# A change to a kernel

A Trainium2 kernel in Tile for eight cores. Each change is traced through the code before it is run; then its result is given, and at the end why.

## The inputs

From the reference program:

~~~python
D_MODEL = 1024
BATCH = 1
SEQ = 1024
DEPTH = 1
HEAD_DIM = 64
ATTN_HEADS = 8
ATTN_KV_HEADS = 2
ATTN_GROUP = ATTN_HEADS // ATTN_KV_HEADS
WINDOW = 128
ATTN_WIDTH = ATTN_HEADS * HEAD_DIM
ATTN_KV_WIDTH = ATTN_KV_HEADS * HEAD_DIM
RET_HEADS = 4
RET_HEAD_DIM = 128
RET_WIDTH = RET_HEADS * RET_HEAD_DIM
RET_CHUNK = 128
PEER_HEADS = 8
PEER_N_KEYS = 128
PEER_N_EXPERTS = PEER_N_KEYS * PEER_N_KEYS
PEER_QUERY_DIM = 256
PEER_HALF_DIM = PEER_QUERY_DIM // 2
PEER_TOPK = 16
PEER_BLOCK = 128
DEEPNORM_ALPHA = (2 * DEPTH) ** 0.25
DEEPNORM_BETA = (8 * DEPTH) ** -0.25
LN_EPS = 1e-5
GN_EPS = 1e-5
IN_SPLITS = (ATTN_WIDTH, ATTN_KV_WIDTH, ATTN_KV_WIDTH, RET_WIDTH, RET_WIDTH, RET_WIDTH, RET_WIDTH, D_MODEL, D_MODEL)
IN_WIDTH = sum(IN_SPLITS)
V_COLUMN_GROUPS = (2, 5)
kernel_name = "hybrid_swa_retention_peer_deepnorm"
_drawn_inputs = setup_float32
def setup_float32(seed: int = 0) -> dict:
    key = jax.random.key(0)
    ks = jax.random.split(key, 16)
    f32 = jnp.float32
    def normal(k, shape, scale):
        return jax.random.normal(k, shape, f32) * scale
    col_scale = np.concatenate([np.full((w,), DEEPNORM_BETA if i in V_COLUMN_GROUPS else 1.0, np.float32)
                                for i, w in enumerate(IN_SPLITS)])
    return {
        "x": normal(ks[0], (BATCH, SEQ, D_MODEL), 1.0),
        "w_in": normal(ks[1], (DEPTH, D_MODEL, IN_WIDTH), D_MODEL ** -0.5) * jnp.asarray(col_scale),
        "attn_sinks": normal(ks[2], (DEPTH, ATTN_HEADS), 0.5),
        "ret_gn_gain": 1.0 + normal(ks[3], (DEPTH, RET_WIDTH), 0.02),
        "w_attn_branch": normal(ks[4], (DEPTH, ATTN_WIDTH, D_MODEL), DEEPNORM_BETA * ATTN_WIDTH ** -0.5),
        "w_ret_branch": normal(ks[5], (DEPTH, RET_WIDTH, D_MODEL), DEEPNORM_BETA * RET_WIDTH ** -0.5),
        "w_out": normal(ks[6], (DEPTH, D_MODEL, D_MODEL), DEEPNORM_BETA * D_MODEL ** -0.5),
        "ln_mix_gain": 1.0 + normal(ks[7], (DEPTH, D_MODEL), 0.02),
        "ln_mix_bias": normal(ks[8], (DEPTH, D_MODEL), 0.02),
        "w_peer_query": normal(ks[9], (DEPTH, D_MODEL, PEER_HEADS * PEER_QUERY_DIM), D_MODEL ** -0.5),
        "peer_sub_keys": normal(ks[10], (DEPTH, 2, PEER_N_KEYS, PEER_HALF_DIM), PEER_HALF_DIM ** -0.5),
        "peer_down": normal(ks[11], (DEPTH, PEER_N_EXPERTS, D_MODEL), D_MODEL ** -0.5),
        "peer_up": normal(ks[12], (DEPTH, PEER_N_EXPERTS, D_MODEL), DEEPNORM_BETA),
        "ln_ffn_gain": 1.0 + normal(ks[13], (DEPTH, D_MODEL), 0.02),
        "ln_ffn_bias": normal(ks[14], (DEPTH, D_MODEL), 0.02),
    }
def setup_float32(seed=0):
    import zlib
    import numpy as np
    out = dict(_drawn_inputs(seed))
    spreads = {}
    factors = {'attn_sinks': 4.683, 'ret_gn_gain': 5.16, 'ln_ffn_gain': 2.741, 'ln_ffn_bias': 2.873}
    for name, (base, spread) in spreads.items():
        noise = np.random.default_rng([zlib.crc32(name.encode()), seed]).standard_normal(out[name].shape)
        drawn = base * np.exp(spread * noise) if base else spread * noise
        out[name] = __import__('jax').numpy.asarray(drawn.astype(out[name].dtype))
    for name, factor in factors.items():
        out[name] = (out[name] * factor).astype(out[name].dtype)
    return out
def setup_inputs():
    return {k: jnp.asarray(v).astype(jnp.bfloat16) for k, v in setup_float32(0).items()}
~~~

## The kernel

This version passes the check below. Parts that the changes do not touch are left out, as marked.

~~~python
import contextlib
import ml_dtypes
import numpy as np
import concourse.bass as bass
import concourse.tile as tile
from concourse import mybir
AF = mybir.ActivationFunctionType
ALU = mybir.AluOpType
AX = mybir.AxisListType
BF = mybir.dt.bfloat16
FH = mybir.dt.float16
F32 = mybir.dt.float32
U32 = mybir.dt.uint32
GRP = [list(range(8))]
ALPHA = 2.0 ** 0.25
EPS = 1e-5
def input_shard_spec():
    return {}
def _tables():
    h = np.arange(4, dtype=np.float64)
    lg = np.log1p(-(2.0 ** (-5.0 - h)))
    pos = np.arange(128, dtype=np.float64)
# ... lines 23 to 46 left out
def kernel(tc, ins, outs):
# ... lines 48 to 61 left out
    NH = 3
    NS = 2
    NC = 8 - NH
    ND = 8 - NS
# ... lines 66 to 69 left out
    V, S, G, T, D = nc.vector, nc.scalar, nc.gpsimd, nc.tensor, nc.sync
    with tc.sbuf_pool(name="c", bufs=1) as gp, \
         tc.tile_pool(name="dr", bufs=1, space=bass.MemoryType.DRAM) as dp, \
         tc.psum_pool(name="pq", bufs=1) as pq, \
         tc.manual_schedule(), contextlib.ExitStack() as es:
        es1 = contextlib.ExitStack()
        cp = es1.enter_context(tc.sbuf_pool(name="p1", bufs=1))
        def ps(dt=F32, shape=(128, 512)):
            return pq.tile(list(shape), dt, name="ps", tag="ps", bufs=7)
        ident = gp.tile([128, 128], BF, name="ident")
        xall = cp.tile([128, 8, 1024], BF, name="xall", tag="w16")
# ... lines 81 to 84 left out
        winA = cp.tile([128, 8, 352], BF, name="winA", tag="winA")
# ... lines 86 to 89 left out
        xp = cp.tile([128, 1024], BF, name="xp", tag="xp")
        D.dma_start(out=xp[:], in_=x_d[0, bass.ds(prev * 128, 128), :])
        wkv = cp.tile([128, 8, 256], BF, name="wkv", tag="wkv")
        D.dma_start(out=wkv[:], in_=win[:, :, 512:768])
        winB = cp.tile([128, 8, 256], BF, name="winB", tag="wB")
        D.dma_start(out=winB[:], in_=win[:, :, bass.ds(pid * 256 + 2816, 256)])
        identh = gp.tile([128, 128], FH, name="identh")
        D.dma_start(out=identh[:], in_=t_idh[:, :])
        tab3 = cp.tile([128, 3, 512], FH, name="tab3")
        D.dma_start(out=tab3[:], in_=t_tab[:, :, :, :].rearrange("p a h t -> p a (h t)"))
        nd = cp.tile([128, 256], BF, name="nd")
        D.dma_start(out=nd[:], in_=t_nd[bass.ds(pid, 1), :, :].rearrange("a p f -> (a p) f"))
        wts = cp.tile([128, 7, 4], FH, name="wts")
        D.dma_start(out=wts[:].rearrange("p m h -> p (m h)"), in_=t_w[bass.ds(pid, 1), :, :].rearrange("a p f -> (a p) f"))
        sink = cp.tile([128, 8], BF, name="sink")
        D.dma_start(out=sink[:], in_=ins["attn_sinks"][0:1, :].to_broadcast([128, 8]))
        gng = cp.tile([128, 512], BF, name="gng")
        D.dma_start(out=gng[:], in_=ins["ret_gn_gain"][0:1, :].to_broadcast([128, 512]))
        xc = cp.tile([128, 1024], BF, name="xc")
        D.dma_start(out=xc[:], in_=x_d[0, bass.ds(pid * 128, 128), :])
        lgr = cp.tile([16, 128], BF, name="lgr")
        D.dma_start(out=lgr[0:8, :], in_=ins["ln_mix_gain"][0].rearrange("(k p) -> k p", p=128))
        D.dma_start(out=lgr[8:16, :], in_=ins["ln_mix_bias"][0].rearrange("(k p) -> k p", p=128))
        sub = cp.tile([128, 2, 128], BF, name="sub")
        D.dma_start(out=sub[:], in_=ins["peer_sub_keys"][0].rearrange("a n d -> n a d"))
        wab = cp.tile([128, 4, 1024], BF, name="wab")
        D.dma_start(out=wab[:], in_=ins["w_attn_branch"][0].rearrange("(k p) n -> p k n", p=128))
        mhalf = gp.tile([128, 8], F32, name="mhalf")
        V.memset(mhalf[:], -0.5)
        hsA = cp.tile([128, 8, 352], FH, name="hsA", tag="hsA")
        hsB = cp.tile([128, 8, 256], FH, name="hsB")
        hA = cp.tile([128, 8, 352], FH, name="hA")
        hB = cp.tile([128, 8, 256], FH, name="hB")
        ckv = cp.tile([128, 512], BF, name="ckv")
        ckva = cp.tile([128, 8, 512], BF, name="ckva", tag="ckva")
        x1T = gp.tile([128, 8, 128], FH, name="x1T")
        x1A = gp.tile([128, 8, 8, 128], FH, name="x1A", tag="x16")
        with tc.collective(replica_groups=GRP, shared_outs=[hA[:], hB[:], ckva[:], x1A[:]], sems=4) as cc:
            xT = gp.tile([128, 8, 1024], BF, name="xT", tag="xT16")
            def tx(b):
                pt = ps(BF, (128, 8, 128))
                for k in range(8):
                    T.transpose(pt[:, k, :], xall[:, b, k * 128:(k + 1) * 128], ident[:])
                V.tensor_copy(xT[:, :, b * 128:(b + 1) * 128], pt[:])
            def mm_pe(b):
                p = ps()
                for k in range(8):
                    T.matmul(p[:, :256], xT[:, k, b * 128:(b + 1) * 128], winB[:, k, :], start=(k == 0), stop=(k == 7))
                return p
            def mm_b(b, eng):
                eng(hsB[:, b, :], mm_pe(b)[:, :256])
# ... lines 141 to 153 left out
            wrb = cp.tile([128, 4, 1024], BF, name="wrb")
# ... lines 155 to 158 left out
            idS = cp.tile([128, 8, 128], BF, name="idS")
            for h in range(8):
                V.tensor_scalar(idS[:, h, :], ident[:], 2.0 ** (-(h + 1)), None, op0=ALU.mult)
            nsk = cp.tile([128, 8], F32, name="nsk")
            V.tensor_scalar(nsk[:], sink[:], -1.0, None, op0=ALU.mult)
            xpT = cp.tile([128, 8, 128], BF, name="xpT")
# ... lines 165 to 169 left out
            kaT = cp.tile([128, 256], FH, name="kaT")
            vp = cp.tile([128, 128], FH, name="vp")
# ... lines 172 to 182 left out
            lgc = cp.tile([128, 16], F32, name="lgc")
            skT = gp.tile([128, 2, 128], BF, name="skT")
# ... lines 185 to 187 left out
            qv = cp.tile([128, 4, 2, 64], FH, name="qv")
            V.tensor_copy(qv[:], fa[:, 0:512].rearrange("p (g m d) -> p m g d", g=2, m=4))
            kdec = cp.tile([128, 512], FH, name="kdec")
            V.tensor_tensor(kdec[:], fa[:, 1280:1792], tab3[:, 1, :], op=ALU.mult)
            vr = fa[:, 1792:2304]
            pt = ps(FH, (128, 8, 128))
            for m in range(4):
                T.transpose(pt[:, m, :], qv[:, m].rearrange("p g d -> p (g d)"), identh[:])
            T.transpose(pt[:, 4, :], fa[:, 512:640], identh[:])
            qaT = cp.tile([128, 4, 128], FH, name="qaT")
            S.mul(qaT[:], pt[:, 0:4, :], 0.125)
            pc = ps()
            for h in range(4):
                T.matmul(pc[:, h * 128:(h + 1) * 128], kdec[:, h * 128:(h + 1) * 128], vr[:, h * 128:(h + 1) * 128], start=True, stop=True)
            V.tensor_copy(ckv[:].rearrange("p (e h) -> p h e", h=4), pc[:].rearrange("p (h e) -> p h e", h=4))
            V.tensor_copy(kaT[:, 128:256], pt[:, 4, :])
# ... lines 204 to 206 left out
            wo = cp.tile([128, 8, 1024], BF, name="wo", tag="w16")
# ... lines 208 to 211 left out
            wqt = [gp.tile([128, 1, 2048], BF, name="wq%d" % q, tag="w4%d" % q) for q in range(4)]
            wqt += [gp.tile([128, 2, 2048], BF, name="wq%d" % q, tag="w8%d" % q) for q in range(2)]
            wq = [t[:, q, :] for t in wqt for q in range(t.shape[1])]
            def load_wq(ks):
                for k in ks:
                    D.dma_start(out=wq[k], in_=ins["w_peer_query"][0, k * 128:(k + 1) * 128, :])
# ... lines 218 to 223 left out
            qrT = cp.tile([128, 4, 128], FH, name="qrT")
            V.tensor_scalar(qrT[:], ptr[:, 0:4, :], 128.0 ** -0.5, None, op0=ALU.mult)
            krT = cp.tile([128, 4, 128], FH, name="krT")
            S.copy(krT[:], ptr[:, 4:8, :])
            fg = cp.tile([128, 512], F32, name="fg")
            G.tensor_tensor(fg[:], fa[:, 2304:2816], gng[:], op=ALU.mult)
            mx = cp.tile([128, 8], F32, name="mx")
            nmx = cp.tile([128, 8], F32, name="nmx")
            pr = cp.tile([128, 8, 256], FH, name="pr", tag="pr")
            sums = cp.tile([128, 8], F32, name="sums")
# ... lines 234 to 255 left out
            esk = cp.tile([128, 8], F32, name="esk")
            V.tensor_tensor(esk[:], nmx[:], nsk[:], op=ALU.subtract)
            S.activation(esk[:], esk[:], AF.Exp)
            tg = cp.tile([128, 512], FH, name="tg")
# ... lines 260 to 263 left out
            qrD = cp.tile([128, 4, 128], FH, name="qrD")
# ... lines 265 to 268 left out
            rP = cp.tile([128, 4, 128], FH, name="rP")
# ... lines 270 to 272 left out
            prT = cp.tile([128, 16, 128], FH, name="prT", tag="winA")
            gsil = cp.tile([128, 512], F32, name="gsil")
            pro = [ps(), ps()]
            def tr_pr(q4):
                p = ps(FH, (128, 8, 128))
                for j in range(8):
                    hd, s = (q4 * 8 + j) // 2, j % 2
                    T.transpose(p[:, j, :], pr[:, hd, s * 128:(s + 1) * 128], identh[:])
                S.copy(prT[:, q4 * 8:(q4 + 1) * 8, :], p[:])
# ... lines 282 to 285 left out
            for h in range(4):
                T.matmul(po(h), rP[:, h, :], vr[:, h * 128:(h + 1) * 128], start=True, stop=False)
                for m in range(7):
                    T.matmul(po(h), qrD[:, h, :], ckv4[:, m, :, h], start=False, stop=(m == 6))
            st = cp.tile([128, 4, 6], F32, name="st")
            mv = cp.tile([128, 4, 2], F32, name="mv")
            rstd = cp.tile([128, 4], F32, name="rstd")
            rn = cp.tile([128, 512], F32, name="rn")
            ret = cp.tile([128, 512], FH, name="ret")
# ... lines 295 to 304 left out
            rsum = cp.tile([128, 8], F32, name="rsum")
# ... lines 306 to 323 left out
            dst0 = cp.tile([128, 4, 1024], BF, name="dst0", tag="ckva")
# ... lines 325 to 327 left out
            lng = cp.tile([128, 1024], BF, name="lng")
            D.dma_start(out=lng[:], in_=ins["ln_mix_gain"][0:1, :].to_broadcast([128, 1024]))
            lnb = cp.tile([128, 1024], BF, name="lnb")
            D.dma_start(out=lnb[:], in_=ins["ln_mix_bias"][0:1, :].to_broadcast([128, 1024]))
            pos = gp.tile([128, 240], U32, name="pos")
            D.dma_start(out=pos[:], in_=t_pos[0:1, :].to_broadcast([128, 240]))
            attn = cp.tile([128, 8, 64], FH, name="attn")
            V.tensor_tensor(attn[:], pav[:].rearrange("p (h d) -> p h d", h=8),
                            rsum[:].unsqueeze(2).to_broadcast([128, 8, 64]), op=ALU.mult)
            aT = cp.tile([128, 8, 128], FH, name="aT")
            af = attn[:].rearrange("p h d -> p (h d)")
            th = cp.tile([128, 2, 1024], FH, name="th", tag="pr")
            tab = cp.tile([128, 2, 1024], FH, name="tab", tag="hsA")
            dwa = gp.tile([128, 8, 8, 128], BF, name="dwa", tag="xT16")
            dwT = [dwa[:, q] for q in range(8)]
            def trans_pe(src, tag="ps"):
                p = pq.tile([128, 8, 128], BF, name=tag, tag=tag, bufs=1 if tag == "sp" else 7)
                for k in range(8):
                    T.transpose(p[:, k, :], src[:, k * 128:(k + 1) * 128], ident[:])
                return p
            def trans(i, src, tag="ps"):
                S.copy(dwT[i], trans_pe(src, tag)[:])
            pa, pb = [ps(), ps()], [ps(), ps()]
            def branch(p, w, c0, hf):
                for c in range(4):
                    T.matmul(p[hf][:], aT[:, c0 + c, :], w[:, c, hf * 512:(hf + 1) * 512], start=(c == 0), stop=(c == 3))
# ... lines 354 to 371 left out
            mg = cp.tile([128, 1024], FH, name="mg")
            mgT = cp.tile([128, 8, 128], FH, name="mgT")
# ... lines 374 to 393 left out
            z1 = cp.tile([128, 1024], F32, name="z1", tag="wB")
            s6 = cp.tile([128, 4, 6], F32, name="s6")
# ... lines 396 to 399 left out
            m2 = cp.tile([128, 2], F32, name="m2")
            V.bn_aggr(m2[:], s6[:])
            r1 = cp.tile([128, 1], F32, name="r1")
            V.tensor_scalar(r1[:], m2[:, 1:2], EPS, None, op0=ALU.add)
            G.tensor_tensor(r1[:], r1[:], mhalf[:, 0:1], op=ALU.pow)
            nb = cp.tile([128, 1], F32, name="nb")
            V.scalar_tensor_tensor(nb[:], m2[:, 0:1], -1.0, r1[:], op0=ALU.mult, op1=ALU.mult)
            x1n = cp.tile([128, 1024], FH, name="x1n")
# ... lines 408 to 420 left out
        x1h = gp.tile([128, 1024], FH, name="x1h")
        G.tensor_tensor(x1h[:], x1n[:], lng[:], op=ALU.mult)
        G.tensor_tensor(x1h[:], x1h[:], lnb[:], op=ALU.add)
        blk = gp.tile([128, 128], F32, name="blk")
        gb2 = gp.tile([128, 2, 128], BF, name="gb2")
        sel = gp.tile([128, 24], FH, name="sel")
        x1p = gp.tile([128, 8, 128], FH, name="x1p")
        pk3 = gp.tile([128, 3, 8, 16], FH, name="pk3")
        pT = gp.tile([128, 3, 128], FH, name="pT")
        x1d = dp.tile([128, 1024], FH, name="x1d")
        qT = cp.tile([128, 16, 128], FH, name="qT", tag="wkv")
        hs_ = gp.tile([128, 16, 128], F32, name="hs_", tag="hs")
        def query(h):
            p = ps()
            for j in range(2):
                for k in range(8):
                    T.matmul(p[:, j * 128:(j + 1) * 128], wq[k][:, (h * 2 + j) * 128:(h * 2 + j + 1) * 128], x1T[:, k, :],
                             start=(k == 0), stop=(k == 7))
            S.copy(qT[:, h * 2:h * 2 + 2, :], p[:, 0:256].rearrange("p (a t) -> p a t", a=2))
        def score(h):
            p = ps()
            for j in range(2):
                T.matmul(p[:, j * 128:(j + 1) * 128], qT[:, h * 2 + j, :], skT[:, j, :], start=True, stop=True)
            V.scalar_tensor_tensor(hs_[:, h * 2:h * 2 + 2, :].bitcast(U32), p[:, 0:256].rearrange("p (a t) -> p a t", a=2).bitcast(U32),
                                   0xFFFFFF80, pos[:, 0:128].unsqueeze(1).to_broadcast([128, 2, 128]),
                                   op0=ALU.bitwise_and, op1=ALU.bitwise_or)
        hv = gp.tile([128, 16, 16], F32, name="hv")
        def top16(rows, vals):
            for r, v in zip(rows, vals):
                V.max(v[:, 0:8], r)
            for r, v in zip(rows, vals):
                V.match_replace(r, v[:, 0:8], r, -3e38)
            for r, v in zip(rows, vals):
                V.max(v[:, 8:16], r)
        def top_half(h):
            top16([hs_[:, h * 2 + u, :] for u in range(2)], [hv[:, h * 2 + u, :] for u in range(2)])
# ... lines 457 to 474 left out
        dwT += [t[:, q] for t in [gp.tile([128, 2, 8, 128], BF, name="dwT%d" % q, tag="w4%d" % q) for q in range(4)] for q in range(2)]
        es1.close()
        p2 = es.enter_context(tc.sbuf_pool(name="p2", bufs=1, reuse_waits="tile"))
        io = p2.tile([128, 128, 16], FH, name="io")
        act = p2.tile([128, 16, NC, 128], FH, name="act")
        uw = p2.tile([128, 16, 1024], BF, name="uw")
        grv = [p2.tile([128, 8, 256], FH, name="grv%d" % c) for c in range(ND)]
        yrv = [p2.tile([128, 8, 128], BF, name="yrv%d" % c, tag="yrv", bufs=ND) for c in range(ND)]
        orb = p2.tile([128, 8, 256], BF, name="orb")
        orw = [orb[(c - ND) * 64:(c - ND + 1) * 64] for c in range(ND, 8)]
        orv = [t[0:64].bitcast(BF) for t in grv] + orw
        es3 = contextlib.ExitStack()
        p3 = es3.enter_context(tc.sbuf_pool(name="p3", bufs=1, reuse_waits="tile"))
        dst = []
        def load_down(q):
            t = p3.tile([128, 2, 1024], BF, name="dst%d" % q, tag="dst", bufs=3)
            D.dma_start(out=t[:], in_=dsrc[:, bass.ds(pid * 16 + 4 + q * 2, 2), :])
            dst.append(t)
        for q in range(3):
            load_down(q)
        def down(i, mid=None):
            for hf in range(2):
                if hf and mid:
                    mid()
                p = ps()
                for k in range(8):
                    T.matmul(p[:, 0:64 * NC], dwT[i][:, k, :], x1A[:, hf * 4:(hf + 1) * 4, k, 0:16 * NC],
                             start=(k == 0), stop=(k == 7))
                S.activation(act[:, i].rearrange("p c (r t) -> p r c t", r=8)[:, hf * 4:hf * 4 + 4],
                             p[:, 0:64 * NC].rearrange("p (r c t) -> p r c t", r=4, c=NC), AF.Gelu)
        hi = p3.tile([128, 16, 16], U32, name="hi")
        cand = p3.tile([128, 8, 112], F32, name="cand")
# ... lines 507 to 523 left out
        eiA = p2.tile([128, NH, 16], U32, name="eiA")
        gcA = p2.tile([128, NH, 16], F32, name="gcA")
        eiF = p3.tile([128, NH, 16], F32, name="eiF")
        pick = p3.tile([128, 2, NH, 8, 16], FH, name="pick")
# ... lines 528 to 531 left out
        def own_head(o, p, cs):
            n = cs.stop - cs.start
            t = p3.tile([128, NH, 8, 16], F32, name="own", tag="own")
            V.tensor_tensor(t[:, cs], p[:, cs.start * 128:cs.stop * 128].rearrange("p (c h k) -> p c h k", c=n, h=8),
                            sel[:, 0:8].unsqueeze(1).unsqueeze(3).to_broadcast([128, n, 8, 16]), op=ALU.mult)
            r = o if o is gcA else eiF
            V.tensor_reduce(r[:, cs], t[:, cs].rearrange("p c h k -> p c k h"), axis=AX.X, op=ALU.add)
            if r is eiF:
                V.tensor_copy(o[:, cs], r[:, cs])
        def pick_index():
            p = ps()
            for c in range(NH):
                for a in range(2):
                    T.matmul(p[:, c * 128:(c + 1) * 128], pick[:, 1 - a, c].rearrange("p h t -> p (h t)"), hk(a),
                             start=(a == 0), stop=(a == 1))
            own_head(eiA, p, slice(0, 1))
            own_head(eiA, p, slice(1, NH))
        def pick_gate():
            p = ps()
            for c in range(NH):
                T.matmul(p[:, c * 128:(c + 1) * 128], pick[:, 0, c].rearrange("p h t -> p (h t)"), hk(2), start=True, stop=True)
            own_head(gcA, p, slice(0, NH))
        def step(i, mid=None):
            if i < 6:
                trans(4 + 2 * i, dst[i][:, 0, :])
                trans(5 + 2 * i, dst[i][:, 1, :])
                if i + 3 < 6:
                    load_down(i + 3)
            down(i, mid)
        tv = p3.tile([128, 8, 16], F32, name="tv")
        for h in range(0, 8, 2):
            top16([cand[:, h + u, :] for u in range(2)], [tv[:, h + u, :] for u in range(2)])
        gt = p3.tile([128, 8, 16], F32, name="gt")
        step(0)
        hie = gp.tile([128, 16, 16, 16], FH, name="hie", tag="hs")
# ... lines 567 to 571 left out
        def load_up(b4):
            D.dma_start(out=uw[:, b4 * 4:(b4 + 1) * 4, :], in_=usrc[:, b4 * 4:(b4 + 1) * 4, :])
        for b4 in range(4):
            load_up(b4)
        ab = p3.tile([128, 2, 128], U32, name="ab")
        tif = tv[:].rearrange("p h k -> p (h k)").bitcast(U32)
        V.tensor_scalar(ab[:, 0, :], tif, 4, 15, op0=ALU.logical_shift_right, op1=ALU.bitwise_and)
        V.tensor_scalar(ab[:, 1, :], tif, 15, None, op0=ALU.bitwise_and)
        abh = p3.tile([128, 2, 8, 16], FH, name="abh")
        V.tensor_copy(abh[:].rearrange("p a h k -> p a (h k)"), ab[:])
        oh = gp.tile([128, 16, 16, 16], FH, name="oh", tag="w80")
        abk = abh[:].rearrange("p a h k -> p (a h) k")
        for rs in (slice(0, 4), slice(4, 16)):
            V.tensor_tensor(oh[:, rs], abk[:, rs].unsqueeze(2).to_broadcast([128, rs.stop - rs.start, 16, 16]),
                            io[:, 0:16, :].unsqueeze(1).to_broadcast([128, rs.stop - rs.start, 16, 16]), op=ALU.is_equal)
        V.tensor_tensor(gt[:], tv[:], tv[:, :, 0:1].to_broadcast([128, 8, 16]), op=ALU.subtract)
        step(3)
        S.activation(gt[:], gt[:], AF.Tanh, scale=0.5)
        G.tensor_tensor(oh[:, 0:4], oh[:, 0:4], hie[:, 0:4], op=ALU.mult)
        V.tensor_tensor(oh[:, 4:16], oh[:, 4:16], hie[:, 4:16], op=ALU.mult)
        for w in (8, 4, 2):
            V.tensor_tensor(oh[:, :, 0:w, :], oh[:, :, 0:w, :], oh[:, :, w:2 * w, :], op=ALU.add)
        V.tensor_tensor(pk3[:, 0:2].rearrange("p a h k -> p (a h) k"), oh[:, :, 0, :], oh[:, :, 1, :], op=ALU.add)
        step(4)
        step(5, pick_index)
        gbuf = {}
        ring = []
        def gather(c, k, up_row):
            t = ring.pop(0)
            G.indirect_dma_start(out=t, out_offset=None, in_=ins["peer_up" if up_row else "peer_down"][0],
                                 in_offset=bass.IndirectOffsetOnAxis(ap=eiA[:, c - NC, k:k + 1], axis=0))
            if up_row:
                rows.append((c, k, t, slot[0]))
            else:
                gbuf[c, k] = t
        rows = []
        def more(tag, n=4):
            t = gp.tile([128, n, 1024], BF, name="gring_" + tag, tag=tag)
            ring.extend(t[:, q, :] for q in range(n))
        todo = [(c, k) for c in range(NC, 8) for k in range(16)]
        gq = [(c, k, False) for c, k in todo] + [(c, k, True) for c in range(ND, 8) for k in range(16)]
        slot = [-1]
        def feed(n):
            for _ in range(n):
                if gq and ring:
                    gather(*gq.pop(0))
        more("hs")
        feed(4)
        gq_ = p3.tile([128, 8, 16], F32, name="gq_")
        V.tensor_scalar(gq_[:], gt[:], -1.0, 1.0, op0=ALU.mult, op1=ALU.add)
        V.reciprocal(gq_[:], gq_[:])
        V.scalar_tensor_tensor(gt[:], gt[:], 1.0, gq_[:], op0=ALU.add, op1=ALU.mult)
        gs = p3.tile([128, 8], F32, name="gs")
        V.tensor_reduce(gs[:], gt[:], axis=AX.X, op=ALU.add)
        V.reciprocal(gs[:], gs[:])
        V.tensor_tensor(gt[:], gt[:], gs[:].unsqueeze(2).to_broadcast([128, 8, 16]), op=ALU.mult)
        V.tensor_copy(pk3[:, 2], gt[:])
        step(6)
        step(7)
        pick_gate()
        pt = ps(FH, (128, 8, 128))
        for a in range(3):
            T.transpose(pt[:, a, :], pk3[:, a].rearrange("p h k -> p (h k)"), identh[:])
        V.tensor_copy(pT[:], pt[:, 0:3, :])
        es3.close()
        p4 = es.enter_context(tc.sbuf_pool(name="p4", bufs=1, reuse_waits="tile"))
        with tc.collective(replica_groups=GRP, shared_outs=[t[:] for t in grv + yrv + [orb]], sems=24) as cc:
            xr, gc, acc = {}, {}, {}
            for c in range(NC, 8):
                gc[c] = gcA[:, c - NC, :]
                cs = slice(c * 16, (c + 1) * 16)
                xr[c] = p4.tile([128, 1024], FH, name="xr%d" % c, tag="xr", bufs=2)
                D.dma_start(out=xr[c][:], in_=x1d[cs, :].unsqueeze(0).to_broadcast([8, 16, 1024]))
                acc[c] = p4.tile([128, 16], F32, name="acc%d" % c)
                V.memset(acc[c][:], 0.0)
            wd, spb, last = {}, {}, {}
            zrow = p4.tile([1, 128], FH, name="zrow")
            V.memset(zrow[:], 0.0)
            def spread(c):
                V.tensor_tensor(gl[c][:], gl[c][:], gc[c], op=ALU.mult)
                wd[c] = p4.tile([128, 16, 16], FH, name="wd%d" % c)
                V.tensor_tensor(wd[c][:], gl[c][:].unsqueeze(2).to_broadcast([128, 16, 16]),
                                sel[:, 8:24].unsqueeze(1).to_broadcast([128, 16, 16]), op=ALU.mult)
            def sparse_up(c, k, t):
                if k == 0:
                    spb[c] = pq.tile([128, 512], F32, name="sp", tag="sp", bufs=1)
                    T.matmul(spb[c][:, 0:128], identh[0:1, :], zrow[:], start=True, stop=False)
                for j in range(8):
                    T.matmul(spb[c][:, j * 16:(j + 1) * 16], t[:, j * 128:(j + 1) * 128], wd[c][:, k, :],
                             start=False, stop=(k == 15 and j == 7))
                ring.append(t)
                if k == 15:
                    ysb[c] = p4.tile([128, 128], FH, name="ysb", tag="ysb", bufs=1)
                    S.copy(ysb[c][:].rearrange("p (t j) -> p j t", j=8), spb.pop(c)[:, 0:128].rearrange("p (j t) -> p j t", j=8))
                    fs[c] = slot[0] + 1
            ysb, fs = {}, {c: 2 * c + 2 + (c < 3 or c == 5) for c in range(ND)}
            HOLD = 10
            def sparse(lag):
                n = 0
                while rows and n < 6 and len(rows) + len(gq) > HOLD and rows[0][3] <= slot[0] - lag and rows[0][0] in wd and done[rows[0][0]] + 2 <= slot[0]:
                    c, k, t, _ = rows.pop(0)
                    sparse_up(c, k, t)
                    n += 1
            def dot(c, k):
                t = gbuf.pop((c, k))
                ring.append(t)
                pd = p4.tile([128, 1024], FH, name="pd", tag="pd", bufs=3)
                if k % 8 == 7:
                    V.scalar_tensor_tensor(pd[:], t, 1.0, xr[c][:], op0=ALU.mult, op1=ALU.mult, accum_out=acc[c][:, k:k + 1])
                else:
                    V.tensor_tensor(pd[:], t, xr[c][:], op=ALU.mult)
                    S.activation(pd[:], pd[:], AF.Copy, accum_out=acc[c][:, k:k + 1])
            gl, Ls, pw = {}, {}, {}
            def weigh_gelu(c):
                gl[c] = p4.tile([128, 16], F32, name="gl", tag="gl", bufs=2)
                S.activation(gl[c][:], acc[c][:], AF.Gelu)
            def weigh_mask(c):
                V.tensor_tensor(gl[c][:], gl[c][:], gc[c], op=ALU.mult)
                Ls[c] = p4.tile([128, 8, 16], FH, name="L", tag="L", bufs=2)
                V.tensor_tensor(Ls[c][:], gl[c][:].unsqueeze(1).to_broadcast([128, 8, 16]),
                                sel[:, 0:8].unsqueeze(2).to_broadcast([128, 8, 16]), op=ALU.mult)
            def weigh_mm(c):
                pw[c] = ps()
                T.matmul(pw[c][:, 0:16], Ls.pop(c)[:].rearrange("p h k -> p (h k)"), sel[:, 8:24], start=True, stop=True)
            def weigh_put(c):
                V.tensor_copy(pT[:, 2, c * 16:(c + 1) * 16], pw.pop(c)[:, 0:16])
            AB = {}
            At = gp.tile([128, 2, 128, 16], FH, name="At", tag="w80")
            Bt = gp.tile([128, 2, 128, 16], FH, name="Bt", tag="w81")
            def onehot(c):
                A, B = At[:, c % 2], Bt[:, c % 2]
                ts_ = slice(c * 16, (c + 1) * 16)
                bc = lambda a: pT[:, a, ts_].unsqueeze(1).to_broadcast([128, 128, 16])
                V.tensor_tensor(A, io[:], bc(0), op=ALU.is_equal)
                V.tensor_tensor(A, A, bc(2), op=ALU.mult)
                V.tensor_tensor(B, io[:], bc(1), op=ALU.is_equal)
                AB[c] = (A, B)
            def gates(c):
                A, B = AB.pop(c)
                gs_ = p4.tile([128, 8, 16, 16], FH, name="gs_", tag="gs_", bufs=2)
                gv = gs_[:].rearrange("p r i t -> p (r i) t")
                for t4 in range(4):
                    p = ps()
                    for j in range(4):
                        t = t4 * 4 + j
                        T.matmul(p[:, j * 128:(j + 1) * 128], B[:, :, t], A[:, :, t], start=True, stop=True)
                    if c < NC:
                        S.copy(gv[:, :, t4 * 4:(t4 + 1) * 4], p[:].rearrange("p (t i) -> p i t", t=4))
                    else:
                        S.copy(gs_[:, :, t4 * 4:(t4 + 1) * 4, :], p[:].rearrange("p (t r i) -> p r t i", t=4, r=8))
                cc.remote_dma_broadcast_einops(grv[c][:], gs_[:].rearrange("p r i t -> p r (i t)"),
                                               remote_sem=cc.sems[c], rearrange="R p S x -> S p R x")
                cc.wait_inc(cc.sems[c], 16, acquire=[grv[c][:]])
            def mult(c, i0=0, i1=16):
                a = act[:, i0:i1, c, :].rearrange("p i (r t) -> p i r t", r=8)
                g = grv[c][:].rearrange("p r (i t) -> p i r t", i=16)[:, i0:i1]
                V.tensor_tensor(a, a, g, op=ALU.mult)
            ups = {}
            def fin_all(qs):
                for q in qs:
                    fin_mean(q)
                for q in qs:
                    fin_norm(q)
                    if slot[0] < 10 or q >= ND:
                        late.append(q)
                    else:
                        fin_out(q)
            def up(c, dh, mid):
                if dh == 0:
                    ups[c] = p4.tile([128, 1024], BF, name="part", tag="part", bufs=2)
                part = ups[c]
                n = 256 if c == ND - 1 and dh else 512
                w = lambda i: act[:, i, c, :] if c < NC else grv[c][:].rearrange("p r (t i) -> p (r t) i", i=16)[:, :, i]
                for d0 in range(dh * 512, dh * 512 + 512, n):
                    p = ps()
                    for i in range(16):
                        if i == 6 and c == 5 and n == 512 or i == 12 and d0 == 512 and n == 256:
                            fin_all(mid)
                        T.matmul(p[:, 0:n], w(i), uw[:, i, d0:d0 + n], start=(i == 0), stop=(i == 15))
                    (S.copy if dh == 0 or d0 > 512 else V.tensor_copy)(part[:, d0:d0 + n], p[:, 0:n])
                if dh:
                    cc.remote_dma_broadcast_einops(yrv[c][:], part[:], remote_sem=cc.sems[8 + c],
                                                   rearrange="R (S t) (c f) -> S (t c) R f", sizes=dict(c=8))
                    cc.wait_inc(cc.sems[8 + c], 16, acquire=[yrv[c][:]])
                if c < 5:
                    fin_all(mid)
            fin, late = {}, []
            def fin_sum(c):
                if c >= ND:
                    p = ps()
                    fin[c] = {"p": p[:, 0:64].bitcast(FH), "b": p}
                    T.transpose(fin[c]["p"], ysb[c][:], identh[:])
                    return
                if c in (2, 3, 4):
                    fin[c] = {}
                    return
                p = ps()
                fin[c] = {"p": p[:, 0:128], "b": p}
                for r in range(8):
                    T.matmul(p[:, 0:128], ident[:], yrv[c][:, r, :], start=(r == 0), stop=(r == 7))
            def fin_z(c):
                f = fin[c]
                f["z"] = p4.tile([128, 128], F32, name="z", tag="z", bufs=3)
                sq = p4.tile([128, 128], F32, name="sq", tag="sq", bufs=1)
                f["ss"] = p4.tile([128, 2], F32, name="ss", tag="ss", bufs=3)
                if "p" not in f:
                    f["p"] = f["z"][:]
                    V.tensor_reduce(f["p"], yrv[c][:].rearrange("p r f -> p f r"), axis=AX.X, op=ALU.add)
                V.scalar_tensor_tensor(f["z"][:], x1p[:, c, :], ALPHA, f["p"], op0=ALU.mult, op1=ALU.add,
                                       accum_out=f["ss"][:, 0:1])
                V.scalar_tensor_tensor(sq[:], f["z"][:], 1.0, f["z"][:], op0=ALU.mult, op1=ALU.mult, accum_out=f["ss"][:, 1:2])
            def fin_mean(c):
                fin[c]["pm"] = (fin[c].get("b") or ps())[:, 128:130]
                T.matmul(fin[c]["pm"], blk[:], fin[c]["ss"][:], start=True, stop=True)
            def fin_norm(c):
                f = fin[c]
                z, pm = f["z"], f["pm"]
                vr = f["vr"] = p4.tile([128, 1], F32, name="vr_", tag="vr_", bufs=3)
                V.tensor_scalar(vr[:], pm[:, 0:1], pm[:, 0:1], -EPS, op0=ALU.mult, op1=ALU.add)
                V.scalar_tensor_tensor(vr[:], pm[:, 1:2], 1.0, vr[:], op0=ALU.mult, op1=ALU.subtract)
                G.tensor_tensor(vr[:], vr[:], mhalf[:, 0:1], op=ALU.pow)
                V.scalar_tensor_tensor(z[:], z[:], pm[:, 0:1], gb2[:, 0, :], op0=ALU.subtract, op1=ALU.mult)
            def fin_out(c):
                f = fin.pop(c)
                z, vr = f["z"], f["vr"]
                ob = p4.tile([128, 128], BF, name="ob", tag="ob", bufs=2)
                V.scalar_tensor_tensor(ob[:], z[:], vr[:], gb2[:, 1, :], op0=ALU.mult, op1=ALU.add)
                cc.remote_dma_broadcast_einops(orv[c], ob[:], remote_sem=cc.sems[16 + c], repeat="R (q c) f -> S q R (c f)", sizes=dict(c=2))
                cc.wait_inc(cc.sems[16 + c], 16, acquire=[orv[c]])
                D.dma_start(out=out[0].flatten().rearrange("(r c q f) -> c q r f", r=8, c=8, q=64)[c], in_=orv[c])
            done = {}
            def dots(n):
                for _ in range(n):
                    if todo and todo[0] in gbuf:
                        c, k = todo.pop(0)
                        dot(c, k)
                        if k == 15:
                            done[c] = slot[0]
            onehot(0)
            more("xT16", 8)
            feed(8)
            step(8)
            step(9)
            more("w40", 2)
            feed(2)
            dots(2)
            gates(0)
            step(10)
            dots(2)
            feed(4)
            onehot(1)
            step(11)
            more("w41", 2)
            feed(2)
            dots(2)
            feed(2)
            step(12)
            dots(2)
            feed(2)
            gates(1)
            onehot(2)
            step(13)
            more("w42", 2)
            feed(2)
            dots(2)
            feed(2)
            step(14)
            mult(0, 0, 13)
            dots(2)
            feed(2)
            onehot(3)
            gates(2)
            step(15)
            more("w43", 2)
            more("x16", 8)
            feed(8)
            mult(0, 13, 16)
            mult(1)
            dots(2)
            feed(4)
            for k in done:
                weigh_gelu(k)
            for s_ in range(12):
                slot[0] = s_
                c, dh = s_ // 2, s_ % 2
                for q in sorted(fs):
                    if s_ == fs[q] + 1:
                        fin_z(q)
                mid = [q for q in sorted(fs) if s_ == fs[q] + 1 + (q < 3)]
                if not dh and 1 <= c < NC - 1:
                    mult(c + 1)
                for k in done:
                    if k < ND and s_ == done[k] + 3:
                        weigh_put(k)
                dots(2)
                if s_ == 10:
                    spread(7)
                while late:
                    fin_out(late.pop(0))
                if s_ == 1:
                    onehot(4)
                for k in list(done):
                    if k >= ND:
                        if s_ == done[k] + 1 and s_ < 10:
                            spread(k)
                        continue
                    if s_ == done[k] + 1:
                        weigh_mask(k)
                    if s_ == max(done[k], 0) + 6:
                        onehot(k)
                dots(1)
                if s_ == 11:
                    sparse(2)
                up(c, dh, mid)
                dots(1 - s_ % 2)
                feed(5 if s_ < 4 else 4 if s_ < 6 else 7)
                if s_ < 11:
                    sparse(3)
                if s_ in (0, 3):
                    gates(3 + s_ // 3)
                for k in list(done):
                    if s_ == done[k]:
                        weigh_gelu(k)
                    elif k < ND and s_ == done[k] + 2:
                        weigh_mm(k)
                    elif k < ND and s_ == max(done[k], 0) + 7:
                        gates(k)
                for q in sorted(fs, reverse=True):
                    if s_ == fs[q]:
                        fin_sum(q)
            def rest(n):
                for _ in range(n):
                    sparse_up(*rows.pop(0)[:3])
            feed(len(gq))
            while late:
                fin_out(late.pop(0))
            assert rows and rows[0][0] == 7
            assert done[7] == 9
            rest(len(rows))
            fin_sum(7)
            fin_sum(5)
            fin_z(7)
            fin_z(5)
            fin_mean(7)
            fin_mean(5)
            fin_norm(7)
            fin_norm(5)
            fin_out(7)
            fin_out(5)
~~~

## The check

Each version is built for the chip and then run in the instruction-level simulator with its race detector on. The run must end, and the outputs must be finite and agree with the reference within bounds. A version can fail by a data race, a semaphore race, a deadlock, NaN or inf, wrong values, a read of memory that it has not written, or a refusal by the build. The simulator fills memory that was never written with NaN and refuses most reads of bytes that still belong to an earlier tile. Tile gives a tile its slot at its first write; tiles of one tag take their slots in the order in which the code first writes them, while other ready work may be reordered; a deadlock over slots is found when the kernel is built. The race detector takes semaphore waits and drains, with what follows from them, as order. Queue order serves between TensorE's matmuls and transposes, except in the row-tile case below; on another engine it does not order a compute instruction's write after an earlier compute instruction's read, whatever the distance. It also counts as data races, when nothing orders them, two engines on one PSUM bank and 32-partition quadrant, reads included; two matmuls from different row tiles of one tiling mode into one bank and quadrant; and two Pool instructions in which different Q7 cores both read or both write the same 16 partitions, the cores being counted from each operand's start partition. A wait on an engine's compute instruction covers its earlier compute instructions. Most reads of SBUF or PSUM bytes last written under another tensor's name are refused, padding included.

## Change 1, to the kernel above

~~~diff
--- before.py
+++ after.py
@@ -771,9 +771,9 @@
                     T.matmul(p[:, 0:128], ident[:], yrv[c][:, r, :], start=(r == 0), stop=(r == 7))
             def fin_z(c):
                 f = fin[c]
-                f["z"] = p4.tile([128, 128], F32, name="z", tag="z", bufs=3)
+                f["z"] = p4.tile([128, 128], F32, name="z", tag="z", bufs=4)
                 sq = p4.tile([128, 128], F32, name="sq", tag="sq", bufs=1)
-                f["ss"] = p4.tile([128, 2], F32, name="ss", tag="ss", bufs=3)
+                f["ss"] = p4.tile([128, 2], F32, name="ss", tag="ss", bufs=4)
                 if "p" not in f:
                     f["p"] = f["z"][:]
                     V.tensor_reduce(f["p"], yrv[c][:].rearrange("p r f -> p f r"), axis=AX.X, op=ALU.add)
@@ -786,7 +786,7 @@
             def fin_norm(c):
                 f = fin[c]
                 z, pm = f["z"], f["pm"]
-                vr = f["vr"] = p4.tile([128, 1], F32, name="vr_", tag="vr_", bufs=3)
+                vr = f["vr"] = p4.tile([128, 1], F32, name="vr_", tag="vr_", bufs=4)
                 V.tensor_scalar(vr[:], pm[:, 0:1], pm[:, 0:1], -EPS, op0=ALU.mult, op1=ALU.add)
                 V.scalar_tensor_tensor(vr[:], pm[:, 1:2], 1.0, vr[:], op0=ALU.mult, op1=ALU.subtract)
                 G.tensor_tensor(vr[:], vr[:], mhalf[:, 0:1], op=ALU.pow)
@@ -866,7 +866,7 @@
                 dots(2)
                 if s_ == 10:
                     spread(7)
-                while late:
+                while late and s_ != 10:
                     fin_out(late.pop(0))
                 if s_ == 1:
                     onehot(4)
~~~

### Trace

1. The hunks, in order.
 - `fin_z`: tag `z` (128x128 F32, 512 bytes per partition) goes from 3 to 4 buffers, and tag `ss` (8 bytes) from 3 to 4.
 - `fin_norm`: tag `vr_` (4 bytes) goes from 3 to 4 buffers.
 - Slot loop: the flush of `late` is skipped at `s_ == 10`. This moves `fin_out` calls, and with them tag `ob`, `cc.sems[16 + c]`, `orv[c]` and the output DMA. No shape or index changes.

2. Schedule of the fins. `fs = 2*c+2+(c<3 or c==5)` gives 0:3, 1:5, 2:7, 3:8, 4:10, 5:13. `fin_z` runs at `fs+1`: slots 4, 6, 8, 9, 11. `mid` runs at slots 5, 7, 9, 9, 11. For q 0 to 3 the test `slot[0] < 10` puts them in `late`: q0 is flushed in slot 6, q1 in slot 8, and q2 and q3 enter during `up` of slot 9. Formerly they left in slot 10; now they leave in slot 11.

3. Where does q6 fall? 14 dots precede the loop, then each slot does 4 (even) or 3 (odd): totals 18, 21, 25, 28, 32. So `done[6]` = 4, and `done[7]` = 9, agreeing with the assert. With 28 ring rows, 42 gathers are issued before slot 0; the first up row goes out in slot 1. `sparse(3)` consumes 6 rows in slot 6, 6 in slot 7, 3 in slot 8 and the sixteenth in slot 9, where `fs[c] = slot[0] + 1` sets `fs[6]` = 10. It then stops, since `spread(7)` comes only at slot 10. `fin_z(6)` is therefore in slot 11 with `mid` = [4, 6].

4. Can the delayed readers starve `z`? Writing order is z0, z1, z2, z3, z4, z6, z7, z5. At slot 11 `fin_z(4)` and `fin_z(6)` are issued before `while late and s_ != 10`, while z2 and z3 still await `fin_out`. That is four live tiles. With three buffers z6 would wait for z2, whose last reader stands behind it on VectorE: a cycle. With four, z4 takes z0's slot (`fin_out(0)`, slot 6) and z6 takes z1's (slot 8). z7 and z5 take those of z2 and z3, read in slot 11, well before `fin_z(7)`. The line `bufs=4` on `z` closes this.

5. The other tags. `ss` is last read by `fin_mean`, in slot 9 for q2 and q3, so it needs less than `z`. `vr_`: vr2 and vr3 are read by `fin_out` early in slot 11; vr4 and vr6 are first written later, in `fin_all(mid)` at `i == 12`, and have slots 0 and 1. vr7 and vr5 come after the loop and reuse vr2 and vr3. `ob` has two buffers: ob of q2 and q3, then q4 waits for q2's send, which is already issued. No later instruction has to run first.

6. PSUM: does the delay hold a bank longer? `fin_out` reads only `z`, `vr` and `gb2`; `pm` and `"b"` end in `fin_norm`. The `ps` rotation of 7 keeps its order.

7. Remote writes: `orv[2]` and `orv[3]` are views of `grv[2]` and `grv[3]`. A peer overwrites them only after `fin_z` has read `yrv` from all cores, and each core sends `yrv[c]` after `up(c)`, which follows `mult(c)`. Sending later keeps that chain. Did the slot-10 sends order anything else? `orv[4]` over `grv[4]` rests on `yrv[4]` in the same way, and q6 and q7 use `orb`, so neither leans on sems 18 or 19.

8. Semaphores and queues. Each `cc.sems[16 + c]` is still incremented for one `fin_out` and awaited once with 16. Could moved waits block peers? Every core runs the same order. `fin_z(4)`, now ahead, needs `yrv[4]`, sent after `up(4, 1)` in slot 9, not anything from `fin_out(2)`. `fin_z(6)` needs the transpose of slot 10. All are earlier, so no cross-core cycle forms.

9. Is q2 or q3 dropped or done twice? `late.pop(0)` and `fin.pop(c)` run once each in slot 11. q6 enters `late` in slot 11 and leaves in the closing `while late`; q4 goes straight out because slot 11 is not below 10. Values are unchanged: `z` and `vr` are not rewritten in between.

10. Space: growth is 512 bytes plus two tiny tiles with padding, per partition. The total cannot be formed from the printed lines, so a small allocation risk stays.

11. Weighing: the riskiest access is the write of z6 while z2 and z3 are unread, closed by `bufs=4`. No race, cycle or changed value follows from the moved flush. The forecast is a pass, with only the unseen space total against it.

Verdict before the run: it passes the check (chance of passing: 91 in 100).

### Result

The version passed the check.

## Why change 1 passed

A near version deadlocked:

~~~text
concourse.bass_interp.DeadlockException: Deadlock detected!
Tile z_2722 (needed by I-2725, InstTensorScalarPtr from kernel.py::780) is waiting for a slot of tag 'z' (without tag= or offset=, a tile's tag is its name) of pool 'p4' (bufs=3); all of that tag's slots are held by z_2551, z_2635, z_2716.
If the tiles on a line above must be live at the same time, raise bufs= for their tag or give some of them another tag.
Core 0, ins I-2726, InstTensorScalarPtr from kernel.py::782 deadlocked waiting for instruction I-2725, InstTensorScalarPtr from kernel.py::780 to complete in instruction I-2726
[cut]
~~~

From that version to this one:

~~~diff
--- before.py
+++ after.py
@@ -772,7 +772,7 @@
             def fin_z(c):
                 f = fin[c]
-                f["z"] = p4.tile([128, 128], F32, name="z", tag="z", bufs=3)
+                f["z"] = p4.tile([128, 128], F32, name="z", tag="z", bufs=4)
                 sq = p4.tile([128, 128], F32, name="sq", tag="sq", bufs=1)
-                f["ss"] = p4.tile([128, 2], F32, name="ss", tag="ss", bufs=3)
+                f["ss"] = p4.tile([128, 2], F32, name="ss", tag="ss", bufs=4)
                 if "p" not in f:
                     f["p"] = f["z"][:]
@@ -787,5 +787,5 @@
                 f = fin[c]
                 z, pm = f["z"], f["pm"]
-                vr = f["vr"] = p4.tile([128, 1], F32, name="vr_", tag="vr_", bufs=3)
+                vr = f["vr"] = p4.tile([128, 1], F32, name="vr_", tag="vr_", bufs=4)
                 V.tensor_scalar(vr[:], pm[:, 0:1], pm[:, 0:1], -EPS, op0=ALU.mult, op1=ALU.add)
                 V.scalar_tensor_tensor(vr[:], pm[:, 1:2], 1.0, vr[:], op0=ALU.mult, op1=ALU.subtract)
~~~

The version holds because tag `z` now has four slots in the one slot, 11, where four of its tiles are live. The condition `s_ != 10` keeps the `fin_out` of chunks 2 and 3 in `late` until slot 11, and there `fin_z` stands before the `while late` flush. `fin_z(4)` and `fin_z(6)` are therefore written while z2 and z3 still await their reader.

With `bufs=4`, z4 takes the slot of z0, read in slot 6, and z6 that of z1, read in slot 8. z7 and z5 follow only after z2 and z3 were read.

The near version differs in three counts, all 3 there. Its message names `z` with bufs=3, held by z_2551, z_2635 and z_2716, with z_2722 waiting at its first write, a `scalar_tensor_tensor` in `fin_z`. Likely these are z2, z3, z4 and z6; the message does not name chunks. z6 needs z2's slot, and z2's last reader, `fin_out(2)`, stands later in the code on the same engine. The rule comes from the text of the check and the message: a tile gets its slot at its first write and waits while all slots of the tag are held.

Of the differing lines only `z` is needed by this count. At slot 11 only ss4 and ss6 are live, and vr2 and vr3 are read before vr4 is written. Raising `z` alone is not run.

On a chip. No chip run of this version is shown, and a pass in the simulator leaves that open.

The trace in hindsight. The forecast was right. Step 4 decided it, on the slots counted in steps 2 and 3: q2 and q3 flushed in slot 11, `fs[6]` = 10, four live tiles of `z`. The recount agrees: 42 gathers before slot 0, `done[6]` = 4, `done[7]` = 9, and sparse trips of 6, 6, 3 and 1 for chunk 6. The near version's message bears out step 4's cycle with three buffers. The result settles the space doubt of step 10, which rested on left-out lines.

To carry over. When a flush of pending readers is moved later, list the tiles of each tag whose first write now precedes it, and compare the live count with `bufs` in that slot.
